# A change to a kernel

A Trainium2 kernel in raw Bass. Each change is traced through the code before it is run; then its result is given, and at the end why.

## The inputs

From the reference program:

~~~python
D_MODEL = 1024
BATCH = 1
SEQ = 512
DEPTH = 2
N_A = max(1, DEPTH // 2)
N_B = DEPTH - N_A
HGRN_HEADS = 8
HGRN_DK = D_MODEL // HGRN_HEADS
HGRN_DV = D_MODEL // HGRN_HEADS
HGRN_FDIM = HGRN_HEADS * HGRN_DK
HGRN_CHUNK = 16
SB_HEADS = 8
SB_HEAD_DIM = 128
SB_DIM = SB_HEADS * SB_HEAD_DIM
SB_QBLOCK = 128
PEER_HEADS = 4
PEER_NKEYS = 128
PEER_N = PEER_NKEYS * PEER_NKEYS
PEER_DK = 256
PEER_TOPK = 16
PEER_TOKEN_BLOCK = 128
NORM_EPS = 1e-6
DEPTH_2 = 1
CONV_CH = 512
CONV_WIDTH = 31
N_HEADS = 8
N_KV_HEADS = 2
HEAD_DIM = 64
WINDOW = 128
ATTN_BLOCK = 128
N_GROUPS = 4
EXPERTS_PER_GROUP = 8
N_EXPERTS = N_GROUPS * EXPERTS_PER_GROUP
EXPERT_TOP_K = 2
D_FF_EXPERT = 512
MOE_BLOCK = 128
Q_DIM = N_HEADS * HEAD_DIM
KV_DIM = N_KV_HEADS * HEAD_DIM
IN_COLS = 2 * CONV_CH + Q_DIM + 2 * KV_DIM + 2 * D_MODEL
_drawn_inputs = setup_inputs
def setup_inputs(seed=0):
    out = dict(first_inputs(seed))
    for name, value in second_inputs(seed + 1).items():
        if name != "x":
            out[name + "_2"] = value
    return out
def setup_inputs(seed=0):
    import zlib
    import numpy as np
    out = dict(_drawn_inputs(seed))
    spreads = {}
    factors = {'norm_mix_g': 3.157,
     'norm_ffn_g': 3.292,
     'hgrn_onorm_g': 2.845,
     'kv_ada_b': 3.149,
     'kv_norm_g': 3.787,
     'ln_conv_g_2': 2.969,
     'ln_conv_b_2': 3.198,
     'sinks_2': 3.951,
     'b_expert_2': 9.667,
     'b_group_2': 3.629}
    for name, (base, spread) in spreads.items():
        noise = np.random.default_rng([zlib.crc32(name.encode()), seed]).standard_normal(out[name].shape)
        drawn = base * np.exp(spread * noise) if base else spread * noise
        out[name] = __import__('jax').numpy.asarray(drawn.astype(out[name].dtype))
    for name, factor in factors.items():
        out[name] = (out[name] * factor).astype(out[name].dtype)
    return out
~~~

## The kernel

This version passes the check below. Parts that the changes do not touch are left out, as marked.

~~~python
import concourse.bass as bass
from concourse import mybir
from contextlib import ExitStack
F32 = mybir.dt.float32
I32 = mybir.dt.int32
U32 = mybir.dt.uint32
ALU = mybir.AluOpType
ACT = mybir.ActivationFunctionType
AXIS_X = mybir.AxisListType.X
P = 128
D = 1024
SEQ = 512
TT = SEQ // P
KD = D // P
# ... lines 15 to 24 left out
def build_program(nc, A, out):
    ctx = ExitStack()
    with ctx:
# ... lines 28 to 43 left out
        psum = ctx.enter_context(nc.psum_tensor("psum", [P, 8, 512], F32))
# ... lines 45 to 55 left out
        def bank(b, off=0, *dims, parts=(0, P)):
            pat, step = [], 1
            for d in reversed(dims or (512,)):
                if isinstance(d, tuple):
                    pat.append([d[0], d[1]])
                    step = d[0] * d[1]
                else:
                    pat.append([step, d])
                    step *= d
            return bass.AP(psum, parts[0] * 4096 + b * 512 + off, [[4096, parts[1]]] + pat[::-1])
# ... lines 66 to 84 left out
        for hf in range(2):
# ... lines 86 to 94 left out
        for hf in range(2):
# ... lines 96 to 101 left out
        for hf in range(2):
# ... lines 103 to 171 left out
        def matmuls(pe, o, lhs, rhs, n, start=True, stop=True):
            for k in range(n):
                last = pe.matmul(o, lhsT=lhs(k), rhs=rhs(k), start=start and k == 0, stop=stop and k == n - 1)
            return last
# ... lines 176 to 1438 left out
        SLOPE = [2.0 ** (-8.0 * (h + 1) / AH) for h in range(AH)]
        CV = lambda c, o, n: mem("r6", c * PADW + o, n)
        K_2 = lambda t0, n, parts=(0, P): mem("r6", CC * PADW + t0, n, parts=parts)
        V_2 = lambda blk, c0=0, n=P: mem("r6", CC * PADW + 5 * P + blk * P + c0, n)
        C_SMALL = CC * PADW + 10 * P
        CCOL = lambda c, r, n=1: mem("r6", C_SMALL + c * CROWS + r, n)
        st2 = lambda off, h, n=2: mem("r6", C_SMALL + 136 + (h % 2) * 64 + off, n)
        SINKS = lambda h=0, n=1: mem("r6", C_SMALL + 264 + h, n)
        MIX2C = lambda k=0, n=1: mem("r6", C_SMALL + 272 + k, n)
        CONV_ROWS = mem("moda", 3 * D, 512, parts=(0, CROWS))
        SQ2 = lambda c: mem("moda", 3 * D + c * 256, 256)
        FINAL_ROW, FFN_ROW, LAST_ROW = (mem("moda", i * D, D) for i in range(3))
        X6 = lambda hf, k, o=0, n=256: mem("r1", hf * 2 * D + k * 256 + o, n)
        Y2 = lambda hf, c, n=256: mem("r0", hf * 2 * D + c * 256, n)
        QO = lambda hf, j, o=0, n=256, parts=(0, P): mem("r0", hf * 2 * D + D + j * 256 + o, n, parts=parts)
        S2 = lambda hf, h, o=0, *dims: mem("r1", (h % 2) * 512 + o, *(dims or (512,)))
        PT2 = lambda hf, h, o=0, n=512: mem("r1", D + (h % 2) * 512 + o, n)
        GC = lambda m, o=0, n=256: mem("r5", m * 256 + o, n)
        GA = lambda m, o=0, n=256: mem("r5", 2 * D + m * 256 + o, n)
        HEAD = lambda h: (64 * (h // 4), 64)
        NGRP, EPG = 4, 8
        NE = NGRP * EPG
        NL = NGRP + NE
        LOGITS = lambda t: m2(M_LG + t * NL, NL)
        ATT2 = [(j, h) for j in range(AH + 2) for h in (j - 2, j - 1, j)]
        def by_head2(order):
            return [f"{name}{j - lag}" for j in range(AH + 2) for lag, name in order if 0 <= j - lag < AH]
        GATES2 = ["gc0", "gc1", "gc2", "gc3", "ga0", "ga1", "ga2", "ga3"]
        apart = lambda order: GATES2 + by_head2(order)
        beside = lambda order, at: [n for j in range(AH + 2) for n in
                                    [f"{name}{j - lag}" for lag, name in order[:at] if 0 <= j - lag < AH] + GATES2[j:j + 1]
                                    + [f"{name}{j - lag}" for lag, name in order[at:] if 0 <= j - lag < AH]]
        PE_HEADS = ((0, "z"), (1, "tr"), (2, "av"))
        ACT_HEADS = ((1, "pt"), (2, "oe"), (0, "ex"))
        C_PE = [(four("turn") + ["g0", "g1", "a0", "a1", "q0", "q1", "kk", "vv"] + heads
                 + middle + four("mc") + last)
                for heads, middle, last in ((apart(PE_HEADS), four("ma") + ["ln1", "ln2"], four("o") + four("turn7_") + ["lg0", "lg1"]),
                                            (beside(PE_HEADS, 1), ["ln1", "ma0", "ma1", "ln2", "ma2", "ma3"],
                                             ["o0", "o2", "o1", "o3", "turn7_0", "turn7_1", "lg0", "turn7_2", "turn7_3", "lg1"]))]
        C_ACT = [(norms + [f"x6_{k}" for k in range(KD)]
                  + ["g0", "g1", "q0", "q1", "kk", "vv"] + heads + four("ysq") + ["lnrms", "silu"]
                  + last)
                 for norms, heads, last in (
                     (["sq5_0", "rms5_0", "sq5_1", "rms5_1", "sq6_0", "rms6_0", "sq6_1", "rms6_1"], apart(ACT_HEADS),
                      ["sq7_0", "rms7_0", "sq7_1", "rms7_1"] + [f"x7_{k}" for k in range(KD)]),
                     ([f"x5_{k}" for k in range(KD)] + ["sq5_1", "rms5_1", "sq6_1", "rms6_1"],
                      [n for n in beside(ACT_HEADS, 3) if n[:2] != "ga"] + four("ga") + four("sc"),
                      ["sq7_0", "rms7_0", "x7_4", "x7_5", "sq7_1", "rms7_1", "x7_6", "x7_7"]))]
        C_DVE = [(norms + ["cv0", "cv1"]
                  + by_head2(((1, "sec"), (0, "fs"), (0, "fm"))) + middle + four("mc")
                  + last + ["lg0", "lg1"])
                 for norms, middle, last in (
                     (["h5_0", "h5_1", "raw0", "raw1"], four("ma") + ["cen", "nrm"], ["h0", "h1", "xn0", "xn1"]),
                     (["h5_1", "raw1"], ["cen", "ma0", "ma1", "nrm", "ma2", "ma3"], ["h0", "xn0", "h1", "xn1"]))]
        C_PE[1][0:0] = four("turn5_")
        c_pe, c_act, c_dve = by_half(C_PE), by_half(C_ACT), by_half(C_DVE)
        LN_BANKS = ((0, 1), (2, 4))
        C_LAST_USE = ["g1", "a1", "q1", "vv", "gc1", "gc3", "ga1", "ga3", "ma3", "mc3", "o1", "o3"]
        def window_pool(pool):
            link = linker(pool, "pool")
            pool.wait_ge(sem("a_dve"), a_dve(1, "lev31"))
            link(pool.iota(RW, pattern=[[1, 2 * P]], base=-P, channel_multiplier=-1, allow_small_or_imprecise_dtypes=True))
            link(pool.affine_select(out=RW, in_=RW, compare_op=ALU.is_ge, fill=NEG, base=P, pattern=[[-1, 2 * P]],
                                    channel_multiplier=1))
            link(pool.affine_select(out=RW, in_=RW, compare_op=ALU.is_ge, fill=NEG, base=-1, pattern=[[1, 2 * P]],
                                    channel_multiplier=-1))
            pool.sem_inc(sem("window"), 1)
        RW = mem("not_first", 256, 2 * P)
        def second_pe(pe, hf):
            on_act = lambda name: pe.wait_ge(sem("c_act"), c_act(hf, name))
            on_dve = lambda name: pe.wait_ge(sem("c_dve"), c_dve(hf, name))
            did = lambda ins: ins.then_inc(sem("c_pe"), 1)
            def turned_both(src):
                for b in range(4):
                    for k in (2 * b, 2 * b + 1):
                        for i in range(2):
                            last = pe.transpose(bank(b, (k % 2) * 256 + i * P, P), src(2 * hf + i, k), ident)
                    did(last)
            def project(i, b, rhs, m):
                w = wslot(i)
# ... lines 1519 to 1529 stand in the diff
                    last = pe.transpose(bank(k // 2, (k % 2) * 256 + t * P, P), mem("r0", (2 + t) * D + k * P, P), ident)
                    if k % 2:
                        did(last)
            def product(i, b, src):
                if b == 0:
                    w_arrived(pe, i)
                w = wslot(i).rearrange("p k n -> p (k n)").rearrange("p (j n) -> p j n", n=D)
                for m in (2 * b, 2 * b + 1):
                    last = matmuls(pe, bank(b, m % 2 * 256, 256), lambda k: w[:, k, m * P:(m + 1) * P], lambda k: src(hf, k), 4)
                did(last)
            x6 = lambda k: X6(hf, k)
            first = marks[f"in2{hf}"]
            if hf == 0:
                pe.wait_ge(sem("c_const"), 16 * C_LOADS)
                pe.wait_ge(sem("b_act"), b_act(1, "sc3"))
                for c in range(CC):
                    last = pe.transpose(bank(0, c * CROWS, CROWS), CONV_ROWS[:, c * P:(c + 1) * P], mem("ident", 0, CROWS, parts=(0, CROWS)))
                last.then_inc(sem("conv_tr"), 1)
            if hf == 0:
                yield
                yield
                on_dve("raw1")
                pe.wait_ge(sem("conv_cols"), 1)
                turned_both(lambda t, k: mem("r0", t * D + k * P, P))
                yield
                on_act("x6_7")
            else:
                pe.wait_ge(sem("c_dve"), c_dve(0, "lg1"))
# ... lines 1558 to 1573 stand in the diff
                for p in range(2):
                    if hf:
                        did(project_tile(i, b + p, 1, 2 * p))
                    else:
                        project(i, b + p, x6, 2 * p)
                        yield
            i = first + 2
            w_arrived(pe, i)
            for b in range(2):
                on_act(f"g{b}")
                for p in range(2):
                    for k in range(KD):
                        for a in range(2):
                            last = pe.matmul(bank(b, p * 256, 256, parts=(64 * a, 64)),
                                             lhsT=wslot(i)[:, k, a * 256 + (2 * b + p) * 64:a * 256 + (2 * b + p) * 64 + 64],
                                             rhs=x6(k), start=k == 0, stop=k == KD - 1, skip_group_check=True)
                did(last)
                yield
            i = first + 3
            w_arrived(pe, i)
            on_dve("cv0")
            did(matmuls(pe, bank(2, 0, 256), lambda k: wslot(i)[:, k, 0:P], x6, KD))
            on_dve("cv1")
            for t in range(2):
                last = matmuls(pe, bank(3, t * P, P), lambda k: X6(hf, k, t * P, P), lambda k: wslot(i)[:, k, P:2 * P], KD)
            did(last)
            yield
            def gate(j):
                i = first + 4 + j // 2
                if j % 2 == 0:
                    w_arrived(pe, i)
                if hf == 0:
                    on_act((["q0", "q1", "kk", "vv"] + GATES2)[j])
                elif j >= 4:
                    on_act(GATES2[j - 4])
                project(i, 4 * hf + j % 4, x6, j % 2 * 2)
            if hf == 0:
                for j in range(KD):
                    gate(j)
                    yield
                on_act("ga3")
            else:
                on_act("vv")
            for j in range(AH + 2):
                h = j
                if h < AH:
                    if h >= 2:
                        on_dve(f"fs{h - 2}")
                    for i in range(2):
                        last = pe.matmul(bank(h % 2, i * 256, 256), lhsT=QO(hf, h % 4, i * P, P, HEAD(h)),
                                         rhs=K_2((2 * hf + i) * P, 2 * P, HEAD(h)), start=True, stop=True)
                    did(last)
                if hf and j < KD:
                    gate(j)
                h = j - 1
                if 0 <= h < AH:
                    on_dve(f"sec{h}")
                    if h:
                        on_act(f"pt{h - 1}")
                    for n in range(4):
                        last = pe.transpose(bank(2, n * P, P), S2(hf, h, n * P, P), ident)
                    did(last)
                h = j - 2
                if 0 <= h < AH:
                    on_act(f"pt{h}")
                    if h:
                        on_act(f"oe{h - 1}")
                    for blk, o, src, n in ((1, 0, P, 2 * P), (0, 0, 0, P), (2, P, 3 * P, P)):
                        last = pe.matmul(bank(3, (h % 2) * 256 + o, n, parts=HEAD(h)),
                                         lhsT=V_2(2 * hf + blk, HEAD(h)[0], 64), rhs=PT2(hf, h, src, n),
                                         start=blk == 1, stop=blk != 1, skip_group_check=True)
                    did(last)
                yield
            on_act("oe7")
            def conv_sum():
                pe.wait_ge(sem("tap"), CW * CC * (hf + 1))
                did(matmuls(pe, bank(LN_BANKS[hf][0], 0, 256), lambda c: ones, lambda c: Y2(hf, c), CC))
            def conv_squares():
                on_act("ysq3")
                did(matmuls(pe, bank(LN_BANKS[hf][1], 0, 256), lambda c: ones, lambda c: SQ2(c), CC))
# ... lines 1654 to 1714 left out
        def second_act(act, hf):
            on_pe = lambda name: act.wait_ge(sem("c_pe"), c_pe(hf, name))
            on_dve = lambda name: act.wait_ge(sem("c_dve"), c_dve(hf, name))
            on_self = lambda name: act.wait_ge(sem("c_act"), c_act(hf, name))
            did = lambda ins: ins.then_inc(sem("c_act"), 1)
# ... lines 1720 to 1725 left out
            if hf:
                for k in range(KD):
                    if k % 2 == 0:
                        on_pe(f"turn5_{k // 2}")
                    did(act.activation(X6(hf, k, 0, P), bank(k // 2, (k % 2) * 256, P), ACT.Copy, scale=MIX2C(k)))
# ... lines 1731 to 1747 left out
            for k in range(KD):
                if k % 2 == 0:
                    on_pe(f"turn{k // 2}")
                did(act.activation(X6(hf, k, hf * P, 256 - hf * P), bank(k // 2, (k % 2) * 256 + hf * P, 256 - hf * P), ACT.Copy,
# ... lines 1752 to 1840 left out
            on_act = lambda name: dve.wait_ge(sem("c_act"), c_act(hf, name))
# ... lines 1842 to 2332 left out
                    sp.wait_ge(sem("c_act"), c_act(1, "silu"))
                    sp.wait_ge(sem("c_pe"), c_pe(1, "ga3"))
                if (e, m) == (1, 2):
                    sp.wait_ge(sem("c_act"), c_act(1, "silu"))
# ... lines 2337 to 2340 left out
                    sp.wait_ge(sem("c_act"), c_act(1, "x7_7"))
# ... lines 2342 to 2475 left out
        nothing = lambda eng: None
# ... lines 2477 to 2540 left out
~~~

## The check

Each version is built for the chip and then run in the instruction-level simulator with its race detector on. The run must end, and the outputs must be finite and agree with the reference within bounds. A version can fail by a data race, a semaphore race, a deadlock, NaN or inf, wrong values, a read of memory that it has not written, or a refusal by the build. The simulator fills memory that was never written with NaN and refuses most reads of bytes that still belong to an earlier tile.

## Change 1, to the kernel above

~~~diff
--- before.py
+++ after.py
@@ -1519,11 +1519,14 @@
                 for p in range(2):
                     last = matmuls(pe, bank(b, p * 256, 256), lambda k: w[:, k, (m + p) * P:(m + p + 1) * P], rhs, KD)
                 did(last)
-            def project_tile(i, b, t, m):
+            def project_tile(i, b, t, m, copied="x6_7"):
                 w = wslot(i)
                 for p in range(2):
-                    last = matmuls(pe, bank(b, p * 256 + t * P, P), lambda k: w[:, k, (m + p) * P:(m + p + 1) * P],
-                                   lambda k: X6(hf, k, t * P, P), KD)
+                    for k in range(KD):
+                        if p == 0:
+                            on_act(copied if b else f"{copied[:3]}{k}")
+                        last = pe.matmul(bank(b, p * 256 + t * P, P), lhsT=w[:, k, (m + p) * P:(m + p + 1) * P],
+                                         rhs=X6(hf, k, t * P, P), start=k == 0, stop=k == KD - 1)
                 return last
             def turned_tile(t):
                 for k in range(KD):
@@ -1558,16 +1561,14 @@
                 pe.wait_ge(sem("first_normed"), 2)
                 turned_tile(0)
                 yield
-                on_act("x5_7")
                 for n, b in (("g", 0), ("a", 2)):
                     i = first + (n == "a")
                     w_arrived(pe, i)
                     for p in range(2):
-                        project_tile(i, b + p, 0, 2 * p)
+                        project_tile(i, b + p, 0, 2 * p, "x5_7")
                         yield
                 on_dve("raw1")
                 turned_tile(1)
-                on_act("x6_7")
             for n, b in (("g", 0), ("a", 2)):
                 i = first + (n == "a")
                 w_arrived(pe, i)
~~~

### Trace

1. The hunks in order.
 - Hunk 1: `project_tile` gains `copied="x6_7"`. The `matmuls` helper becomes an explicit k loop with a wait on `c_act` before each matmul of p == 0. It touches PSUM banks 0 to 3, X6 in "r1", the weight slots and semaphore `c_act`.
 - Hunk 2a: `on_act("x5_7")` is removed ahead of the tile 0 projections (hf == 1).
 - Hunk 2b: those calls pass `"x5_7"`.
 - Hunk 2c: `on_act("x6_7")` is removed after `turned_tile(1)`; the tile 1 calls keep the default.

2. Names of the new waits. `copied[:3]` is "x5_" or "x6_", so bank 0 waits for x5_0..x5_7 or x6_0..x6_7. For hf == 1, C_ACT[1] starts with `[f"x5_{k}" ...]`, then `"sq5_1", "rms5_1", "sq6_1", "rms6_1"`, then `x6_0..x6_7`. All sixteen names exist. The ACT loops issue `did(act.activation(...))` in k order, one increment each, and ScalarE is a strict FIFO. If x5_0 ends at count v, x5_k ends at v+k. The waits are monotone and met by one incrementing engine. No semaphore race shows here.

3. Arguments of the calls. "g" has b = 0, so p = 0 calls `project_tile(i, 0, 0, 0, "x5_7")` and p = 1 calls it with bank 1. "a" uses banks 2 and 3. Only bank 0 takes the graded waits; banks 1 to 3 take `copied` whole, eight times, of which seven are already met.

4. Do the matmuls read X6 before it is written? In bank 0, tile 0, matmul k = 0 follows x5_0, k = 3 follows x5_3, and k = 7 follows x5_7. It reads `X6(hf, k, 0, P)`, which is what x5_k writes: `X6(hf, k, 0, P)`. Tile 1 reads `X6(1, k, 128, 128)`, written by x6_k as `X6(hf, k, hf * P, 256 - hf * P)` = offset 128, width 128. The inner p = 1 pass has no wait but follows k = 7 of p = 0 in PE program order, so all eight columns are present. That closes the SBUF side.

5. Arithmetic and flags. The old call passed `start and k == 0` and `stop and k == n - 1` with n = KD = 8; the new one writes `start=k == 0, stop=k == KD - 1`. Output `bank(b, p * 256 + t * P, P)` and the lhsT slice (m + p) * P are unchanged. The two inner groups still run one after the other. The values are the same if ordering holds.

6. What does ACT still read in PSUM when the early matmuls write? `turned_tile` puts block k at `bank(k // 2, (k % 2) * 256 + t * P, P)`. For tile 0:
 - x5_0 reads bank 0, columns 0..127.
 - x5_1 reads bank 0, columns 256..383.
 - x5_2 and x5_3 read bank 1, and so on up to x5_7 in bank 3.

 The first new matmul (p = 0, k = 0) writes bank 0, columns 0..127, after x5_0 only. Its bytes are those x5_0 finished with, so the bytes do not overlap x5_1's.

7. Is that matmul ordered with x5_1? The bank is the same, bank 0, and both span all 128 partitions, hence all four quadrants. PE waits for count v only; x5_1 raises v+1 on completion. ACT's only wait in this loop is at even k, `on_pe(f"turn5_{k // 2}")`, so x5_1 starts once x5_0 and turn5_0 allow and never waits for the projection. turn5_0 precedes both and orders neither against the other. In the old text `on_act("x5_7")` was what put the whole ACT read of bank 0 ahead of the first matmul. After the change nothing orders the k = 0 matmul with x5_1.

8. Does a disjoint column range excuse it? The Trainium skill's PSUM page says two engines on one bank × quadrant at once raise PSUM_COLLISION even at disjoint columns, with colliding readers mostly getting wrong data, and that the guard must go by bank × quadrant. So the pair from step 7 is a bank conflict. The kernel's own attention stage fits this rule: `av` of head h writes bank 3 at `(h % 2) * 256`, yet waits `on_act(f"oe{h - 1}")`, the reader of the other half.

9. Rest of bank 0. Matmul k = 1 waits for x5_1, the last reader of bank 0's transposed tile, so k = 1..7 write bank 0 while ACT reads banks 1 to 3. The p = 1 pass over columns 256..383 comes after x5_7. The exposure in tile 0 is one matmul against one copy.

10. Tile 1. x6_0 reads bank 0 columns 128..255, x6_1 reads 384..511. `project_tile(i, 0, 1, 0)` with k = 0 writes columns 128..255 after x6_0. The same unordered pair recurs, k = 0 matmul against x6_1. With `on_act("x6_7")` removed, no other wait covers it; `w_arrived` concerns the weights, and its body is left out. The intervening `on_dve("raw1")` precedes the transposes, hence precedes x6_1.

11. Could time alone separate them? PE still issues the transposes of k = 2..7 after turn5_0, and ACT may finish x5_1 in that time. That is likely on some schedules but is not an order: no semaphore carries it. A detector that looks only at actual overlap or only at bytes could miss the pair; one that works from ordering and banks would report it.

12. Banks 1 to 3. `project_tile(i, 1, 0, 2)` waits for x5_7 at k = 0, and bank 0's k = 7 has already waited for it, so every copy is done before those banks are written. Tile 1 is alike with x6_7. This closes.

13. Deadlock. x5_k needs turn5_{k//2}, and all four turn5 increments are issued by `turned_tile(0)` before the first projection. x6_k needs turn0..turn3, all issued by `turned_tile(1)` before tile 1's projections. No PE wait stands ahead of an increment it needs. This closes. No allocation changes, and the operands keep the same memories and shapes.

14. Weighing. Data reads, counts, accumulation and progress all hold. The one fault is bank 0: the k = 0 matmul is released by x5_0 (and by x6_0) while x5_1 (and x6_1) still has to read the same bank and quadrants. Tile 0's pair is met first. The forecast is a PSUM bank conflict reported as a data race, with some room left for a detector that goes by bytes or by actual overlap.

Verdict before the run: it fails with a data race (chance of passing: 27 in 100).

### Result

The version failed with a data race.

~~~text
PsumBankConflict: PSUM bank conflict (core 0): PE WRITE(psum) and the earlier Activation READ(psum) both use PSUM bank 0, partitions 0-31, and nothing orders them: the earlier instruction is Activation instruction #497 and engine PE is only synchronized with Activation instructions through #496.
Prior Instruction I-9931 : ACT Activation out=[dt.float32@arena_set+24832:[[53056, 128], [1, 128]]] in=[dt.float32@psum_set+256:[[4096, 128], [1, 128]], 0, dt.float32@arena_set+46729:[[53056, 128], [1, 1]], 0] func=ActivationFunctionType.Copy  update:S[c_act]++1
Current Instruction I-4808 :  PE Matmult wait:S[c_act]>=73 out=[dt.float32@psum_set:[[4096, 128], [1, 128]]] in=[dt.float32@arena_set+24576:[[53056, 128], [1, 128]], dt.float32@arena_set+4096:[[53056, 128], [1, 128]]] start_tensor_calc=True stop_tensor_calc=False tile_size=(128, 128) tile_position=(0, 0) 
~~~

## Trying a fix

Step 7 found this fault. `c_act>=73` covers x5_0, Activation #496; #497 is x5_1, reading `psum_set+256`, bank 0. A repair must release each matmul on bank 0 only after both copies of the block's pair; step 10's x6_1 shares that line.

~~~diff
--- before.py
+++ after.py
@@ -1525,5 +1525,5 @@
                     for k in range(KD):
                         if p == 0:
-                            on_act(copied if b else f"{copied[:3]}{k}")
+                            on_act(copied if b else f"{copied[:3]}{k | 1}")
                         last = pe.matmul(bank(b, p * 256 + t * P, P), lhsT=w[:, k, (m + p) * P:(m + p + 1) * P],
                                          rhs=X6(hf, k, t * P, P), start=k == 0, stop=k == KD - 1)
~~~

With `k | 1` the k = 0 matmul waits for x5_1, or x6_1 in tile 1, the last reader of bank 0; later copies read banks 1 to 3. Each X6 column is still awaited, and names stop at 7. Every awaited copy needs only transposes issued before the projection, so no deadlock follows. The remaining risk is that a removed wait also covered something in left-out lines. Chance of passing: 93 in 100.

The patched version passed the check.

The run confirms that `k | 1` supplies the missing order; the patched version was not run on a chip. It orders more than needed. "each matmul on bank 0 only after both copies of the block's pair" is false: k = 0 alone needed it, and k = 2, 4 and 6 give up overlap with one copy each. "needs only transposes" is false for x6: `C_ACT[1]` puts `sq5_1` to `rms6_1` before x6_0. What those wait for stands in left-out lines, so the printed code alone does not show that tile 1 cannot deadlock; the passing run shows that it ended.

## Why change 1 failed

The deciding rule, from the Trainium skill's PSUM page, is that engines are kept apart by bank and quadrant, not by byte. Before the change, `on_act("x5_7")` protected tile 0's first matmul and `on_act("x6_7")` tile 1's. On a chip the pair would be exposed too: when the accesses overlap it raises `PSUM_COLLISION` and the reader mostly gets wrong data. Whether they overlap in time on a chip was not run.

The trace in hindsight. The forecast was right, by the real cause. Step 7 decided it, with step 8 supplying the bank rule.

Step 3 is false where it says "eight times, of which seven are already met". Bank 0's k = 7 wait has already required x5_7 or x6_7, so all eight waits in each of banks 1 to 3 are already met, as step 12 implies. By the same wait, step 9 is false for k = 7: that matmul comes after x5_7, so ACT is no longer reading banks 1 to 3 for tile 0's copies.

Step 8's remark that oe is "the reader of the other half" rests on left-out ScalarE lines. Step 11's doubt about a detector that goes by bytes or actual overlap was a guess. The result settles it: the checker reported disjoint columns for want of an order.

Step 10's tile 1 pair was not reported by any run. In the patched version the same `k | 1` orders it.

To carry over. When one wait for all PSUM evacuations is split into a wait per copy, and matmuls then overwrite those banks, check that the first write to each bank and quadrant is ordered after the last copy reading any column of that bank in that quadrant, not only after the copy that yields its operand.
